# A change to a kernel

A Trainium2 kernel in Tile. Each change is traced through the code before it is run; then its result is given, and at the end why.

## The inputs

From the reference program:

~~~python
D_MODEL = 1024
BATCH = 1
SEQ = 512
DEPTH = 1
HEAD_DIM = 64
N_MOBA_HEADS = 6
N_SB_HEADS = 6
N_MEM_HEADS = 4
MOBA_WIDTH = N_MOBA_HEADS * HEAD_DIM
SB_WIDTH = N_SB_HEADS * HEAD_DIM
MEM_WIDTH = N_MEM_HEADS * HEAD_DIM
N_MEM = 256
MOBA_BLOCK = 256
MOBA_TOPK = 3
MOBA_QCHUNK = 64
SB_QBLOCK = 128
N_BUCKETS = 32
MAX_DISTANCE = 128
N_GROUPS = 4
EXPERTS_PER_GROUP = 8
N_EXPERTS = N_GROUPS * EXPERTS_PER_GROUP
EXPERT_TOPK = 2
D_EXPERT = 512
MOE_BLOCK = 256
N_BRANCH = 3
PROJ_WIDTH = 3 * MOBA_WIDTH + 3 * SB_WIDTH + MEM_WIDTH + N_BRANCH * D_MODEL
DEEPNORM_ALPHA = (2.0 * DEPTH) ** 0.25
DEEPNORM_BETA = (8.0 * DEPTH) ** -0.25
LN_EPS = 1e-5
NEG = -1e30
kernel_name = "hybrid_moba_stickbreak_memxattn_hiermoe_deepnorm"
_drawn_inputs = setup_inputs
def setup_inputs(seed: int = 0) -> dict:
    key = jax.random.key(seed)
    ks = jax.random.split(key, 20)
    f32 = jnp.float32
    L, D = DEPTH, D_MODEL
    def nrm(k, shape, scale):
        return jax.random.normal(k, shape, f32) * scale
    return {
        "x": nrm(ks[0], (BATCH, SEQ, D), 1.0),
        "mem": nrm(ks[1], (BATCH, N_MEM, D), 1.0),
        "w_in": nrm(ks[2], (L, D, PROJ_WIDTH), D ** -0.5),
        "w_mem_kv": nrm(ks[3], (L, D, 2 * MEM_WIDTH), D ** -0.5),
        "rel_bias": nrm(ks[4], (N_BUCKETS, N_MOBA_HEADS), 0.5),
        "w_br_moba": nrm(ks[5], (L, MOBA_WIDTH, D), MOBA_WIDTH ** -0.5),
        "w_br_sb": nrm(ks[6], (L, SB_WIDTH, D), SB_WIDTH ** -0.5),
        "w_br_mem": nrm(ks[7], (L, MEM_WIDTH, D), MEM_WIDTH ** -0.5),
        "w_out": nrm(ks[8], (L, D, D), D ** -0.5 * DEEPNORM_BETA),
        "ln1_g": 1.0 + nrm(ks[9], (L, D), 0.02),
        "ln1_b": nrm(ks[10], (L, D), 0.02),
        "w_router_group": nrm(ks[11], (L, D, N_GROUPS), D ** -0.5),
        "b_router_group": nrm(ks[12], (L, N_GROUPS), 0.01),
        "w_router_expert": nrm(ks[13], (L, D, N_EXPERTS), D ** -0.5),
        "b_router_expert": nrm(ks[14], (L, N_EXPERTS), 0.01),
        "w_gate": nrm(ks[15], (L, N_EXPERTS, D, D_EXPERT), D ** -0.5),
        "w_up": nrm(ks[16], (L, N_EXPERTS, D, D_EXPERT), D ** -0.5),
        "w_down": nrm(ks[17], (L, N_EXPERTS, D_EXPERT, D), D_EXPERT ** -0.5 * DEEPNORM_BETA),
        "ln2_g": 1.0 + nrm(ks[18], (L, D), 0.02),
        "ln2_b": nrm(ks[19], (L, D), 0.02),
    }
def setup_inputs(seed=0):
    import zlib
    import numpy as np
    out = dict(_drawn_inputs(seed))
    spreads = {}
    factors = {'b_router_group': 7.592, 'b_router_expert': 7.561, 'ln2_g': 2.913, 'ln2_b': 2.842}
    for name, (base, spread) in spreads.items():
        noise = np.random.default_rng([zlib.crc32(name.encode()), seed]).standard_normal(out[name].shape)
        drawn = base * np.exp(spread * noise) if base else spread * noise
        out[name] = __import__('jax').numpy.asarray(drawn.astype(out[name].dtype))
    for name, factor in factors.items():
        out[name] = (out[name] * factor).astype(out[name].dtype)
    return out
~~~

## The kernel

This version passes the check below. Parts that the changes do not touch are left out, as marked.

~~~python
import math
from contextlib import ExitStack
import numpy as np
import concourse.bass as bass
import concourse.tile as tile
from concourse import mybir
from concourse._compat import with_exitstack
from concourse.masks import make_identity
F32 = mybir.dt.float32
F32R = mybir.dt.float32r
BF16 = mybir.dt.bfloat16
I32 = mybir.dt.int32
U32 = mybir.dt.uint32
AF = mybir.ActivationFunctionType
ALU = mybir.AluOpType
AX = mybir.AxisListType
PSUM = bass.MemoryType.PSUM
DRAM = bass.MemoryType.DRAM
P = 128
S = 512
D = 1024
KT = D // P
TT = S // P
NE = 32
FE = 512
ALPHA = 2.0 ** 0.25
EPS = 1e-5
NEG = -1e30
N_EARLY = 7
WB, LOOK = 2, 1
F_M, F_A, F_B = 3.9, 3.9, 3.9
H = (slice(0, 64), slice(64, 128))
RA, RB, RC, RD = 6, 4, 4, 2
HALF = 2048
MIDP = 8
CW = 184
BIG = 8192.0
SHARED = ((1, 0), (1, 1), (2, 0), (2, 1))
XTB = 2
HTB = 1
FIRST = (2, 1)
OUT = ((0, 0), (0, 1), (1, 0), (1, 1), (2, 0), (3, 0), (2, 1), (3, 1))
ORDER = "G0 G1 T0 G2 L0 T1 G30 L1 R0 G31 A0 T2 L2 T3 R1 L3 R2 A1 R3 A2 A3"
@with_exitstack
def layer(ctx, tc, xT, xn, memT, w_qk, w_v, w_mk, w_mv, w_g, w_o, rb, oh, ln, wr, br,
          we, cst, out):
    nc = tc.nc
    ve, sc, pe, gp = nc.vector, nc.scalar, nc.tensor, nc.gpsimd
    def pool(name, bufs=1, space=None, side=None, waits=None):
        kw = dict(name=name, bufs=bufs)
        if waits is not None:
            kw["reuse_waits"] = waits
        if space is not None:
            kw["space"] = space
        if side is not None:
            kw["side"] = side
        return tc.tile_pool(**kw)
    cpool = ctx.enter_context(pool("const"))
    ident = cpool.tile([P, P], F32, name="ident")
    make_identity(nc, ident)
    sc.preload_act_table_set("natural_log_exp_and_others")
    def after(ins, first):
        tc.add_manual_dep(ins.ins, first.ins.name, mybir.DependencyInfo(mybir.DependencyClass.NoSync, mybir.DependencyReason.DATA),
                          reason="order")
    ostk = ctx.enter_context(ExitStack())
    wstk = ctx.enter_context(ExitStack())
    xstk = ctx.enter_context(ExitStack())
    pstk = ctx.enter_context(ExitStack())
    ps = pstk.enter_context(pool("ps1", space=PSUM))
    yp = wstk.enter_context(pool("yp"))
    gpool = wstk.enter_context(pool("gates"))
    wp = wstk.enter_context(pool("wp"))
    xp = xstk.enter_context(pool("xp"))
    astk = ExitStack()
    xh = xp.tile([P, KT, S], F32R, name="xh")
    xl = xp.tile([P, KT, S], F32R, name="xl")
    yh = yp.tile([P, KT, S], F32R, name="yh")
    yl = yp.tile([P, KT, S], F32R, name="yl")
    vm = xp.tile([P, 2, 256], F32, name="vm")
    km = [[xp.tile([P, 256], F32R, name=f"km{i}{j}") for j in range(2)] for i in range(2)]
    identb = cpool.tile([P, P], BF16, name="identb")
    ve.tensor_copy(identb, ident)
    maskb = cpool.tile([P, P], BF16, name="maskb")
    def split(dst_h, dst_l, src, eng=None):
        if eng is ve:
            ve.tensor_copy(dst_h, src)
        else:
            sc.copy(dst_h, src)
        (gp if eng is gp else ve).tensor_tensor(out=dst_l, in0=src, in1=dst_h.bitcast(F32), op=ALU.subtract)
    def bank(tag):
        return ps.tile([P, 512], F32, name=tag, tag=tag, bufs={"pj": 3, "z": 4, "y": 1}[tag])
    def wload(src, cols=1024, keep=None, parts=1):
        raw = wp.tile([P, 1024], F32, name="wraw", tag="wraw", bufs=3)
        if keep is not None:
            h, l = (keep.tile([P, 1024], F32R, name=f"wo{i}", tag=f"wo{i}", bufs=4) for i in "hl")
        else:
            h = wp.tile([P, 1024], F32R, name="wh", tag="wh", bufs=WB)
            l = wp.tile([P, 1024], F32R, name="wl", tag="wl", bufs=WB)
        for i in range(parts):
            r = slice(i * cols // parts, (i + 1) * cols // parts)
            jobs.last = nc.sync.dma_start(raw[:, r], src[:, r])
            split(h[:, r], l[:, r], raw[:, r], None if keep is None else gp)
        return h, l
    def mm3(o, pairs, start=True, stop=True):
        n = len(pairs)
        for i, (lh, ll, rh, rl) in enumerate(pairs):
            pe.matmul(o, lh, rh, start=start and i == 0, stop=False)
            pe.matmul(o, ll, rh, start=False, stop=False)
            pe.matmul(o, lh, rl, start=False, stop=stop and i == n - 1)
    class Jobs:
        def __init__(self):
            self.jobs, self.pos, self.gen, self.loaded = [], 0, None, {}
        def add(self, name, src, body, cols=1024):
            self.jobs.append((name, src, cols, body))
        def load(self, i, parts=1):
            if i < len(self.jobs) and i not in self.loaded:
                self.loaded[i] = wload(self.jobs[i][1], self.jobs[i][2], parts=parts)
# ... lines 118 to 130 left out
        def fill(self, us):
            while us > 0:
                c = self.step()
                if c is None:
                    return
                us -= c
        def finish(self, name):
            last = max(i for i, j in enumerate(self.jobs) if j[0] == name)
            while self.pos <= last:
                self.step()
    jobs = Jobs()
    def proj_T(rhs_h, rhs_l, n, done):
        def body(w):
            o = bank("pj")
            for k in range(0, KT, 2):
                mm3(o[:, :n], [(w[0][:, j * P:(j + 1) * P], w[1][:, j * P:(j + 1) * P], rhs_h[:, j, :], rhs_l[:, j, :])
                               for j in (k, k + 1)], start=k == 0, stop=k == KT - 2)
                yield 6 * max(n, 256) / 512 * 0.216
            done(o)
        return body
    def put_q(res):
        def done(o):
            for a in range(2):
                qh = ap.tile([P, S], F32R, name="qh", tag="qh", bufs=4)
                ql = ap.tile([P, S], F32R, name="ql", tag="ql", bufs=4)
                own, oth = H[a], H[1 - a]
                sc.mul(qh[own], o[own], 0.125)
                ve.scalar_tensor_tensor(out=ql[own], in0=o[own], scalar=0.125, in1=qh[own].bitcast(F32),
                                        op0=ALU.mult, op1=ALU.subtract)
                ve.tensor_copy(qh[oth], qh[own].bitcast(F32))
                ve.tensor_copy(ql[oth], ql[own].bitcast(F32))
                res.append((qh, ql))
        return done
    def put_k(res, n=S, dst=None):
        def done(o):
            for a in range(2):
                kk = ap.tile([P, S], F32R, name="kk", tag="kk", bufs=4) if dst is None else dst[a]
                sc.copy(kk[H[a], :n], o[H[a], :n])
                res.append(kk)
            for a in range(2):
                own, oth = H[a], H[1 - a]
                ve.tensor_tensor(out=res[a][oth, :n], in0=o[own, :n], in1=res[a][own, :n].bitcast(F32), op=ALU.subtract)
        return done
# ... lines 174 to 176 left out
            def body(w):
                for t in (2 * s, 2 * s + 1):
                    if c == 0:
                        acc[t] = bank("pj")
                    mm3(acc[t][:, :384],
                        [(xh[:, 2 * c + j, t * P:(t + 1) * P], xl[:, 2 * c + j, t * P:(t + 1) * P],
                          w[0][:, j * 384:(j + 1) * 384], w[1][:, j * 384:(j + 1) * 384]) for j in range(2)],
                        start=c == 0, stop=c == 3)
                    if c == 3:
                        sc.copy(v[:, t, :], acc[t][:, :384])
                    yield 0.98
# ... lines 188 to 191 left out
    def put_y(i, yps):
        sc.copy(yh[:, i, :], yps)
        ve.tensor_tensor(out=yl[:, i, :], in0=yps, in1=yh[:, i, :].bitcast(F32), op=ALU.subtract)
    last_exp = [None]
    class Soft:
        def __init__(self, q, k, v, vcol, ytile, i, bias):
            self.q, self.k, self.v, self.vcol, self.ytile, self.i, self.bias = q, k, v, vcol, ytile, i, bias
            self.w = 256 if bias is None else (i + 1) * P
        def scores(self):
# ... lines 201 to 203 left out
            for a in range(2):
# ... lines 205 to 207 left out
                s_ = ap.tile([P, S], F32, name="s_", tag="s_", bufs=4)
                st = ap.tile([P, 4], F32, name="st", tag="st", bufs=6)
# ... lines 210 to 218 left out
        def turn(self):
            w = self.w
            self.pT = []
            for a in range(2):
                tp = bank("z")
                for j in range(w // P):
                    pe.transpose(tp[:, j * P:(j + 1) * P], self.p[a][:, j * P:(j + 1) * P], ident)
                pT = ap.tile([P, 512], F32, name="pT", tag="pT", bufs=6)
                sc.copy(pT[:, :w], tp[:, :w])
                self.pT.append(pT)
        def values(self):
            i, n = self.i, self.w // P
            if i == 0:
                ycur[0] = bank("y")
            for j in range(n):
                for a in range(2):
                    pe.matmul(ycur[0][H[a], i * P:(i + 1) * P], self.v[:, j, self.vcol + a * 64:self.vcol + a * 64 + 64],
                              self.pT[a][:, j * P:(j + 1) * P], start=j == 0, stop=j == n - 1)
            if i == TT - 1:
                put_y(self.ytile, ycur[0])
    ycur = [None]
    pipe = []
    def advance(unit, us):
        pipe.insert(0, unit)
        if unit is not None:
            unit.scores()
        if len(pipe) > 1 and pipe[1] is not None:
            pipe[1].turn()
        if len(pipe) > 2:
            u = pipe.pop()
            if u is not None:
                u.values()
        jobs.fill(us)
    class Stick(Soft):
        def scores(self):
# ... lines 254 to 256 left out
            for a in range(2):
# ... lines 258 to 261 left out
                keep = ap.tile([P, S], F32, name="keep", tag="keep", bufs=3)
                s_ = ap.tile([P, S], F32, name="s_", tag="s_", bufs=4)
# ... lines 264 to 271 left out
    mh = mp.tile([P, KT, 256], F32R, name="mh")
    ml = mp.tile([P, KT, 256], F32R, name="ml")
    accm = {}
    def mem_v(c):
        def body(w):
            for t in range(2):
                if c == 0:
                    accm[t] = bank("pj")
                mm3(accm[t][:, :256], [(mh[:, 4 * c + j, t * P:(t + 1) * P], ml[:, 4 * c + j, t * P:(t + 1) * P],
                                        w[0][:, j * 256:(j + 1) * 256], w[1][:, j * 256:(j + 1) * 256])
                                       for j in range(4)], start=c == 0, stop=c == 1)
                if c == 1:
                    sc.copy(vm[:, t, :], accm[t][:, :256])
                yield 1.3
        return body
# ... lines 287 to 293 left out
    for c in range(2):
        raw = mp.tile([P, 1024], F32, name="mraw", tag="mraw", bufs=2)
# ... lines 296 to 304 left out
    for k2 in range(4):
        if k2 == 2:
            jobs.load(4)
        raw = mp.tile([P, 1024], F32, name="xraw", tag="xraw", bufs=4)
# ... lines 309 to 312 left out
    tmpt = mp.tile([P, P], F32, name="tmpt")
# ... lines 314 to 319 left out
    zero = ap.tile([P, S], F32, name="zero")
    ve.memset(zero, 0.0)
    va = ap.tile([P, TT, 384], F32, name="va")
    vb = ap.tile([P, TT, 384], F32, name="vb")
    gts = {}
    def add_gate(n):
        def done(o):
            t = gpool.tile([P, S], F32, name="gt", tag="gt", bufs=N_EARLY)
            after(sc.activation(out=t, in_=o, func=AF.Sigmoid), last_exp[0])
            gts[n] = t
        jobs.add(f"g{n}", w_g[n // 3 * 4 + n % 3], proj_T(xh, xl, S, done))
# ... lines 331 to 343 left out
    def bias():
        ve.memset(rbt[32:33, :], 1.0)
        sc.dma_start(rbt[0:32, :], rb)
        sc.dma_start(oht, oh)
        pb = bank("z")
        pe.matmul(pb[0:6, 0:384], rbt, oht, start=True, stop=True)
        ve.tensor_copy(vrow, pb[0:6, 0:384])
        sc.dma_start(scr, vrow)
        sc.dma_start(bh[:, :, 0:256], bass.AP(scr.tensor, scr.offset, [[1, P], [384, 6], [1, 256]]))
        sc.dma_start(far, scr[:, 382:383].rearrange("h c -> c h").to_broadcast([P, 6]))
        gp.tensor_copy(bh[:, :, 256:512], far.unsqueeze(2).to_broadcast([P, 6, 256]))
    bstk = ExitStack()
    biasp = bstk.enter_context(pool("bias", side="right"))
    bh = biasp.tile([P, 6, S], F32, name="bh")
    dp = bstk.enter_context(pool("dscr", space=DRAM))
    rbt = biasp.tile([33, 6], F32, name="rbt")
    oht = biasp.tile([33, 384], F32, name="oht")
    vrow = biasp.tile([6, 384], F32, name="vrow")
    far = biasp.tile([P, 6], F32, name="far")
    scr = dp.tile([6, 384], F32, name="scr")
# ... lines 364 to 387 left out
    x1 = x1pool.tile([P, TT, D], F32, name="x1")
    ring2 = ctx.enter_context(pool("ring2", bufs=RB, side="right", waits="tile"))
    op = ostk.enter_context(pool("outp", side="right"))
    mpool = ostk.enter_context(pool("merged", side="right"))
# ... lines 392 to 394 left out
    def add_branch(ct):
        def body(w):
            acc = gpool.tile([P, S], F32, name="macc", tag="macc", bufs=1)
            tmp = gpool.tile([P, S], F32, name="mtmp", tag="mtmp", bufs=1)
# ... lines 399 to 410 left out
            mg[ct] = (p.tile([P, S], F32R, name="mgh", tag="mgh", bufs=2),
                      p.tile([P, S], F32R, name="mgl", tag="mgl", bufs=2))
# ... lines 413 to 445 left out
    def ring():
        k = nring[0] % (RA + RB + RC + RD)
        nring[0] += 1
        if k < RB:
            return ring2.tile([P, HALF], F32, name="r2", tag="r2")
        if k < RA + RB:
            return ring1.tile([P, HALF], F32, name="r1", tag="r1")
        if k < RA + RB + RC:
            return ring3.tile([P, HALF], F32, name="r3", tag="r3")
        return ring4.tile([P, HALF], F32, name="r4", tag="r4")
    def fetch(e, j, c, t=None):
        t = ring() if t is None else t
        if isinstance(e, int):
            cuts = (0, HALF // 2, HALF) if (e, j, c) == (NE - 1, 2, 1) else (0, HALF)
            for a, b in zip(cuts, cuts[1:]):
                after(nc.sync.dma_start(t[:, a:b], we[e, j, :, c * HALF + a:c * HALF + b]), lastw[0])
        else:
            nc.sync.dma_start(t, we[bass.ds(e, 1), j].rearrange("o p f -> p (o f)")[:, c * HALF:(c + 1) * HALF])
        return t
    pieces = {}
    def weights(e, j, c):
        if (e, j, c) not in pieces:
            ahead(1)
        return pieces.pop((e, j, c))
    def pieces_of(p):
        return [(e, j, c) for j in range(3) for c in range(2) for e in (2 * p, 2 * p + 1)]
    todo = [x for p in range(16) for x in pieces_of(p)]
    todo[4:15] = todo[4:6] + todo[8:15] + todo[6:8]
    taken = [0]
    def ahead(n, ts=()):
        for i in range(n):
            e, j, c = todo[taken[0]]
            taken[0] += 1
            pieces[e, j, c] = fetch(e, j, c, ts[i] if i < len(ts) else None)
    lnb = op.tile([P, 2, D], F32, name="lnb")
    wrt = op.tile([P, KT * 40], F32, name="wrt")
    cs2 = op.tile([P, 160], F32, name="cs2")
    brt = op.tile([P, 40], F32, name="brt")
# ... lines 484 to 494 left out
    jobs.finish("g23")
    jobs.load(len(jobs.jobs) - 1)
    xstk.close()
    wo2[0] = ostk.enter_context(pool("wo2", side="right", waits="tile"))
    wo = [wload(w_o[k], keep=wo2[0]) for k in (4, 5, 6, 7)]
    jobs.finish("br7")
    lastw[0] = jobs.last
    pstk.close()
    ps = ctx.enter_context(pool("ps2", space=PSUM, waits="tile"))
    def bank3(tag):
        return ps.tile([P, 512], F32, name=tag, tag=tag, bufs={"gu": 2, "dn": 2, "xgp": 1, "ht": 1, "cb": 2}[tag])
    half = cpool.tile([P, 1], F32, name="half")
    ve.memset(half, -0.5)
    rw = op.tile([P, TT, 96], F32, name="rw")
    sm = op.tile([P, TT, 8], F32, name="sm")
    def norm(t, sm, gb, sp):
        v, x = sm[:, t, :], x1[:, t, :]
        ve.tensor_scalar(out=v[:, 2:3], in0=v[:, 0:1], scalar1=v[:, 1:2], scalar2=-1.0 / D, op0=ALU.add, op1=ALU.mult)
        sq = sp.tile([P, D], BF16, name="sq", tag="sq", bufs=1)
        sc.activation(out=sq, in_=x, func=AF.Square, bias=v[:, 2:3], accum_out=v[:, 3:4])
        ve.tensor_scalar(out=v[:, 4:5], in0=v[:, 3:4], scalar1=1.0 / D, scalar2=EPS, op0=ALU.mult, op1=ALU.add)
        gp.tensor_tensor(out=v[:, 5:6], in0=v[:, 4:5], in1=half, op=ALU.pow)
# ... lines 517 to 524 left out
    wstk.close()
    ring1 = ctx.enter_context(pool("ring1", bufs=RA, waits="tile"))
    xbp = ctx.enter_context(pool("xb", waits="tile"))
    rpool = ctx.enter_context(pool("rout", waits="tile"))
    gpool2 = ctx.enter_context(pool("slots", waits="tile"))
    cs = rpool.tile([P, CW], F32, name="cs")
    nc.sync.dma_start(cs, cst[:, 0:CW])
    nc.sync.dma_start(cs2, cst[:, CW:CW + 160])
    t = xbp.tile([P, 3 * HALF], F32, name="xb", tag="xb")
    ahead(3, [t[:, i * HALF:(i + 1) * HALF] for i in range(3)])
    ahead(RA)
    i128 = cs[:, 0:128]
    i128b = rpool.tile([P, P], BF16, name="i128b")
    ve.tensor_copy(i128b, i128)
    tok1, npair, lim, tile0 = cs[:, 128:132], cs[:, 132:148], cs[:, 148:180], cs[:, 180:184]
    trib = rpool.tile([P, P], BF16, name="trib")
    oneb = rpool.tile([P, P], BF16, name="oneb")
    ve.tensor_copy(trib, cs2[:, 0:128])
    ve.memset(oneb, 1.0)
    e64b = rpool.tile([P, NE], BF16, name="e64b")
    ve.tensor_copy(e64b, cs2[:, 128:160])
    gmx = rpool.tile([P, TT, 16, 3], F32, name="gmx")
    d0 = rpool.tile([P, TT, 2, 16], F32, name="d0")
    ab = rpool.tile([P, TT, NE], BF16, name="ab")
    wk = rpool.tile([P, TT, 2, 2], F32, name="wk")
    oh2 = rpool.tile([P, TT, 2, NE], F32, name="oh2")
    dst = rpool.tile([P, TT, 2], F32, name="dst")
    i32 = i128[:, 0:NE]
    def turn_x(t):
        xts = []
        for c in range(2):
            tp = bank3("gu")
            xt = op.tile([P, 4, P], F32, name="xt", tag="xt", bufs=XTB)
            for j in range(4):
                k = 4 * c + j
                pe.transpose(tp[:, j * P:(j + 1) * P], x1[:, t, k * P:(k + 1) * P], ident)
            sc.copy(xt.rearrange("p k t -> p (k t)"), tp)
            xts.append(xt)
        return xts
    def route(t, xts):
        lp = bank3("cb")[:, 0:40]
        for k in range(KT):
            pe.matmul(lp, xts[k // 4][:, k % 4, :], wrt[:, k * 40:(k + 1) * 40], start=k == 0, stop=k == KT - 1)
        w = rw[:, t, :]
        ix = op.tile([P, 16], U32, name="ix", tag="ix", bufs=2)
        lg, lm, mg, m8, pen = w[:, 0:40], w[:, 40:72], w[:, 72:80], w[:, 80:88], w[:, 88:92]
        a0, a1 = oh2[:, t, 0, :], oh2[:, t, 1, :]
        ve.tensor_tensor(out=lg, in0=lp, in1=brt, op=ALU.add)
        ve.max(mg, lg[:, 0:8])
        ve.max_index(ix[:, 0:8], mg, lg[:, 0:8])
        ve.tensor_scalar(out=pen, in0=i128[:, 0:4], scalar1=ix[:, 0:1], scalar2=NEG, op0=ALU.not_equal, op1=ALU.mult)
        ve.tensor_tensor(out=lm.rearrange("p (g e) -> p g e", e=8), in0=lg[:, 8:40].rearrange("p (g e) -> p g e", e=8),
                         in1=pen.unsqueeze(2).to_broadcast([P, 4, 8]), op=ALU.add)
        ve.max(m8, lm)
        ve.max_index(ix[:, 8:16], m8, lm)
        ve.tensor_scalar(out=a0, in0=i32, scalar1=ix[:, 8:9], scalar2=None, op0=ALU.is_equal)
        ve.scalar_tensor_tensor(out=ab[:, t, :], in0=i32, scalar=ix[:, 9:10], in1=a0, op0=ALU.is_equal, op1=ALU.add)
        ve.tensor_scalar(out=a1, in0=i32, scalar1=ix[:, 9:10], scalar2=None, op0=ALU.is_equal)
    def rank(t):
# ... lines 584 to 591 left out
        ve.tensor_tensor(out=c2, in0=cp, in1=lim, op=ALU.is_gt)
        ve.scalar_tensor_tensor(out=c2, in0=c2, scalar=BIG, in1=cp, op0=ALU.mult, op1=ALU.add)
        junk = op.tile([P, NE], F32, name="junk", tag="junk", bufs=1)
        for j, a in enumerate((a0, a1)):
            ve.scalar_tensor_tensor(out=junk, in0=a, scalar=1.0, in1=c2, op0=ALU.mult, op1=ALU.mult,
                                    accum_out=dst[:, t, j:j + 1])
# ... lines 598 to 601 left out
    def settle():
        lg, mg, m8 = rw[:, :, 0:4], rw[:, :, 72:80], rw[:, :, 80:88]
        q = op.tile([P, TT, 8], F32, name="rq")
        ve.tensor_tensor(out=q[:, :, 0:4], in0=lg, in1=mg[:, :, 0:1].to_broadcast([P, TT, 4]), op=ALU.subtract)
        ve.tensor_tensor(out=q[:, :, 4], in0=m8[:, :, 1], in1=m8[:, :, 0], op=ALU.subtract)
        last_act[0] = sc.activation(out=q[:, :, 0:5], in_=q[:, :, 0:5], func=AF.Exp)
        ve.tensor_reduce(out=q[:, :, 5], in_=q[:, :, 0:4], axis=AX.X, op=ALU.add)
        ve.scalar_tensor_tensor(out=q[:, :, 5], in0=q[:, :, 4], scalar=1.0, in1=q[:, :, 5], op0=ALU.add, op1=ALU.mult)
        ve.reciprocal(out=wk[:, :, 0, 0], in_=q[:, :, 5])
        ve.tensor_tensor(out=wk[:, :, 1, 0], in0=wk[:, :, 0, 0], in1=q[:, :, 4], op=ALU.mult)
        g2 = op.tile([P, 2 * TT, 2, NE], F32, name="g2", tag="sq", bufs=1)[:, 0:TT]
        ve.tensor_tensor(out=g2.rearrange("p t j e -> p (t j) e"), in0=oh2.rearrange("p t j e -> p (t j) e"),
                         in1=wk.rearrange("p t j c -> p (t j) c")[:, :, 0:1].to_broadcast([P, 2 * TT, NE]), op=ALU.mult)
        ve.tensor_tensor(out=gmx[:, :, :, 0:2], in0=g2[:, :, 0, :].rearrange("p t (a b) -> p t a b", b=2),
                         in1=g2[:, :, 1, :].rearrange("p t (a b) -> p t a b", b=2), op=ALU.add)
        ve.tensor_tensor(out=d0.rearrange("p t j a -> p (t j) a"),
                         in0=dst.rearrange("p t j -> p (t j)").unsqueeze(2).to_broadcast([P, 2 * TT, 16]),
                         in1=npair.unsqueeze(1).to_broadcast([P, 2 * TT, 16]), op=ALU.add)
    class Pair:
        def __init__(self, p):
            self.p, self.y_h, self.y_l = p, [None, None], [None, None]
        def start(self):
            if self.p < 2:
                self.sel = gpool2.tile([P, TT, P], F32, name="sel", tag="sel", bufs=2)
            else:
                self.sel = gpool2.tile([P, 2 * TT, P], BF16, name="sel", tag="sel", bufs=2)[:, 0:TT, :]
            self.xg = gpool2.tile([P, KT, P], F32, name="xg", tag="xg", bufs=2)
        def select(self, t, d=None):
            if d is None:
                d = (d0[:, t, 0, self.p:self.p + 1], d0[:, t, 1, self.p:self.p + 1])
            i = i128 if self.p < 2 else i128b
            ve.tensor_scalar(out=self.sel[:, t, :], in0=i, scalar1=d[0], scalar2=None, op0=ALU.is_equal)
            ve.scalar_tensor_tensor(out=self.sel[:, t, :], in0=i, scalar=d[1], in1=self.sel[:, t, :],
                                    op0=ALU.is_equal, op1=ALU.add)
        def gather(self, c, bank="xgp"):
            o = bank3(bank)
            for j in range(4):
                k = 4 * c + j
                if self.p < 2:
                    srcs = [(x1[:, t, k * P:(k + 1) * P], self.sel[:, t, :]) for t in range(TT)]
                else:
                    srcs = [(xb[0][:, i, t, k * P:(k + 1) * P], self.sel[:, t, :]) for t in range(TT) for i in range(3)]
                for i, (a, b) in enumerate(srcs):
                    pe.matmul(o[:, j * P:(j + 1) * P], a, b, start=i == 0, stop=i == len(srcs) - 1)
            sc.copy(self.xg[:, 4 * c:4 * c + 4, :], o.rearrange("p (k t) -> p k t", t=P))
        def info(self):
            sp = bank3("ht" if self.p == 0 else "xgp")
            for t in range(TT):
                if self.p < 2:
                    pe.matmul(sp[:, 0:3], self.sel[:, t, :], gmx[:, t, self.p, :], start=t == 0, stop=t == TT - 1)
                else:
                    for i in range(3):
                        pe.matmul(sp[:, 0:3], self.sel[:, t, :], gmb[0][:, i, t, self.p, :], start=t + i == 0,
                                  stop=t + i == TT + 1)
            si = ep.tile([P, 8], F32, name="si", tag="si", bufs=3)
            ve.tensor_copy(si[:, 0:3], sp[:, 0:3])
            ve.tensor_copy(si[H[1], 0:1], sp[H[1], 1:2])
            self.si = si
        def places(self, n=P):
            self.sT = late[0].tile([P, S], F32R, name="sT", tag="sT", bufs=1)
            spot = self.si[0:n, 4:8]
            ve.tensor_tensor(out=spot, in0=self.si[0:n, 2:3].to_broadcast([n, TT]), in1=tile0[0:n], op=ALU.subtract)
            ve.tensor_tensor(out=self.sT[0:n].rearrange("p (t i) -> p t i", i=P), op=ALU.is_equal,
                             in0=spot.unsqueeze(2).to_broadcast([n, TT, P]),
                             in1=i128[0:n].unsqueeze(1).to_broadcast([n, TT, P]))
        def room(self, c, dt=F32R):
            if dt is F32R:
                self.y_h[c] = late[0].tile([P, 512], F32R, name=f"y_h{c}", tag=f"y_h{c}", bufs=1)
            self.y_l[c] = late[0].tile([P, 512], dt, name=f"y_l{c}", tag=f"y_l{c}", bufs=1)
        def finish(self, c, o):
            if self.y_h[c] is None:
                sc.copy(self.y_l[c], o)
            else:
                split(self.y_h[c], self.y_l[c], o)
        def combine(self, ts, cs=(0, 1), sums=None, banks=("cb", "cb"), n=P):
            for t in ts:
                for c in cs:
                    o = bank3(banks[c])
                    r = slice(c * 512, (c + 1) * 512)
                    sT = self.sT[0:n, t * P:(t + 1) * P]
                    if self.y_h[c] is None:
                        pe.matmul(o, sT.bitcast(F32), self.y_l[c][0:n], start=True, stop=True)
                    else:
                        pe.matmul(o, sT, self.y_h[c][0:n], start=True, stop=False)
                        pe.matmul(o, sT, self.y_l[c][0:n], start=False, stop=True)
                    if sums is None:
                        ve.tensor_tensor(out=x1[:, t, r], in0=x1[:, t, r], in1=o, op=ALU.add)
                    else:
                        ve.scalar_tensor_tensor(out=x1[:, t, r], in0=x1[:, t, r], scalar=1.0, in1=o, op0=ALU.mult,
                                                op1=ALU.add, accum_out=sums[:, t, c:c + 1])
    xb = [None]
    def split3(c):
        r = slice(c * 512, (c + 1) * 512)
        for t in range(TT):
            d = late[0].tile([P, 512], F32, name="r3", tag=("sT", "sq")[t % 2], bufs=1)
            b = [xb[0][:, i, t, r] for i in range(3)]
            sc.copy(b[0], x1[:, t, r])
            ve.tensor_tensor(out=d, in0=x1[:, t, r], in1=b[0], op=ALU.subtract)
            sc.copy(b[1], d)
            ve.tensor_tensor(out=b[2], in0=d, in1=b[1], op=ALU.subtract)
    def split_gates():
        gmb[0] = g = late[0].tile([P, 3, TT, 16, 3], BF16, name="gmb")
        f = lambda a: a.rearrange("p t a c -> p (t a c)")
        r = late[0].tile([P, TT * 48], F32, name="gr", tag="sq", bufs=1)
        ve.tensor_copy(f(g[:, 0]), f(gmx))
        ve.tensor_tensor(out=r, in0=f(gmx), in1=f(g[:, 0]), op=ALU.subtract)
        ve.tensor_copy(f(g[:, 1]), r)
        ve.tensor_tensor(out=f(g[:, 2]), in0=r, in1=f(g[:, 1]), op=ALU.subtract)
    late, gmb = [None], [None]
    pairs = [Pair(p) for p in range(16)]
    pairs[0].start()
    first = []
    def project(t, cols=(0, 1)):
        ts = slice(t * P, (t + 1) * P)
        os_ = [bank3("dn") for c in cols]
        for ks in (range(3), range(3, 4)):
            for c, o in zip(cols, os_):
# ... lines 719 to 721 left out
        for c, o in zip(cols, os_):
            r = slice(c * 512, (c + 1) * 512)
            ve.scalar_tensor_tensor(out=x1[:, t, r], in0=x1[:, t, r], scalar=1.0, in1=o, op0=ALU.mult, op1=ALU.add,
                                    accum_out=sm[:, t, c:c + 1])
        if 1 in cols:
            norm(t, sm, lnb, op)
    def gather0(t):
        for k in range(KT):
            pe.matmul(first[k // 4][:, k % 4 * P:k % 4 * P + P], x1[:, t, k * P:(k + 1) * P], pairs[0].sel[:, t, :],
                      start=t == 0 and k % 4 == 0, stop=t == TT - 1, skip_group_check=True)
    def place(t):
        rank(t)
        pairs[0].select(t, (dst[:, t, 0:1], dst[:, t, 1:2]))
    with tc.manual_schedule(engines={mybir.EngineType.PE}):
        xt_ = {}
        for step in ORDER.split():
            t = int(step[1])
            if step[0] == "G":
# ... lines 740 to 754 left out
    def overflow_table():
        ov = late[0].tile([P, 8, NE], F32, name="ov", tag="ov", bufs=1)
        ove = late[0].tile([1, 20], F32, name="ove")
        ovi = late[0].tile([1, 20], I32, name="ovi")
        dv = late[0].tile([P, TT, 2], F32, name="dv")
        over.extend((ovi, dv))
        ovt = late[0].tile([1, 16, NE], F32, name="ovt", tag="sT", bufs=1)
        cp = bank3("ht")[:, 0:NE]
        for t in range(TT):
            pe.matmul(cp, oneb, ab[:, t, :], start=t == 0, stop=t == TT - 1)
        cnt, nb, inc, exc = (ov[:, i, :] for i in range(4))
        ve.tensor_copy(cnt, cp)
        ve.tensor_scalar(out=nb, in0=cnt, scalar1=64.5, scalar2=None, op0=ALU.is_gt)
# ... lines 768 to 770 left out
        ve.tensor_tensor_scan(out=inc, data0=ov[:, 4, :], data1=nb, initial=0.0, op0=ALU.mult, op1=ALU.add)
        ve.tensor_tensor(out=exc, in0=inc, in1=nb, op=ALU.subtract)
        ve.tensor_tensor(out=ovt, in0=ov[0:1, 2:3, :].to_broadcast([1, 16, NE]),
                         in1=i128[0:1, 0:16].unsqueeze(2).to_broadcast([1, 16, NE]), op=ALU.is_le)
        ve.tensor_reduce(out=ove[:, 0:16], in_=ovt, axis=AX.X, op=ALU.add)
        ve.tensor_scalar(out=ove[:, 0:16], in0=ove[:, 0:16], scalar1=float(NE - 1), scalar2=None, op0=ALU.min)
# ... lines 777 to 779 left out
        for t in range(TT):
            for j in range(2):
                ve.scalar_tensor_tensor(out=ov[:, 6, :], in0=oh2[:, t, j, :], scalar=1.0, in1=lim,
                                        op0=ALU.mult, op1=ALU.mult, accum_out=ov[:, 5, 16 + 2 * t + j:17 + 2 * t + j])
        ve.tensor_tensor(out=rf, in0=dst.rearrange("p a b -> p (a b)"), in1=base, op=ALU.subtract)
        ve.tensor_scalar(out=hi, in0=rf, scalar1=0.5 * BIG, scalar2=-BIG, op0=ALU.is_gt, op1=ALU.mult)
        ve.scalar_tensor_tensor(out=rf, in0=rf, scalar=63.5, in1=hi, op0=ALU.add, op1=ALU.add)
        ve.tensor_scalar(out=hi, in0=rf, scalar1=63.5, scalar2=None, op0=ALU.is_gt)
# ... lines 788 to 793 left out
        ve.tensor_scalar(out=low, in0=base, scalar1=64.0, scalar2=-64.0, op0=ALU.mult, op1=ALU.add)
        ve.tensor_tensor(out=low, in0=low, in1=rf, op=ALU.add)
        ve.tensor_scalar(out=hi, in0=hi, scalar1=0.5, scalar2=-8192.0, op0=ALU.is_lt, op1=ALU.mult)
        ve.tensor_tensor(out=dv.rearrange("p a b -> p (a b)"), in0=low, in1=hi, op=ALU.add)
    ostk.close()
    ring3 = ctx.enter_context(pool("ring3", bufs=RC, waits="tile"))
    ep = ctx.enter_context(pool("ep", side="right", waits="tile"))
    ring4 = ctx.enter_context(pool("ring4", bufs=RD, side="right", waits="tile"))
    once = ExitStack()
    oncep = once.enter_context(pool("once", side="right", waits="tile"))
    t = oncep.tile([P, 2 * HALF], F32, name="once")
    ahead(2, [t[:, 0:HALF], t[:, HALF:]])
    ahead(RC + RD)
    after(sc.preload_act_table(AF.Silu), last_act[0])
    def fold(dst, src):
        a, b = H
        lo = ep.tile([P, 512], F32, name="lo", tag="lo", bufs=1)
        sc.copy(lo[a], src[b])
        dst = lo if dst is None else dst
        ve.tensor_tensor(out=dst[a], in0=src[a], in1=lo[a], op=ALU.add)
        return dst
    def colmm(o, n, lhs, rhs):
        for k in range(n):
            pe.matmul(o[H[k % 2]], lhs(k), rhs(k), start=k < 2, stop=k >= n - 2)
    def row(tag, dt=F32):
        return ep.tile([64, 512], dt, name=tag, tag=tag, bufs=1)
    def up(p, j):
        o = bank3("gu")
        for k in range(KT):
            for q in range(2):
                if k % 4 == 0:
                    w = held[q] = weights(2 * p + q, j, k // 4)
                pe.matmul(o[H[q]], pairs[p].xg[:, k, H[q]], held[q][:, k % 4 * 512:k % 4 * 512 + 512],
                          start=k == 0, stop=k == KT - 1)
        return o
    def hidden(p, g, u):
        gs = ep.tile([P, 512], F32, name="g", tag="g", bufs=1)
        hs = ep.tile([P, 512], F32, name="u", tag="u", bufs=1)
        sc.activation(out=gs, in_=g, func=AF.Silu)
        ve.scalar_tensor_tensor(out=hs, in0=u, scalar=pairs[p].si[:, 0:1], in1=gs, op0=ALU.mult, op1=ALU.mult)
        return hs
    def turn(u, n=P):
        hp = bank3("ht")
        for k in range(4):
            pe.transpose(hp[:, k * n:(k + 1) * n], u[:, k * P:(k + 1) * P], ident[0:n, 0:n])
        hT = late[0].tile([P, 4, P], F32, name="hT", tag="hT", bufs=1)
        sc.copy(hT[:, :, 0:n], hp[:, 0:4 * n].rearrange("p (k t) -> p k t", t=n))
        return hT
    def down(p, hT, c):
        pair = pairs[p]
        pair.room(c, F32 if p == 15 and c == 1 else F32R)
        o = bank3("dn")
        w = [weights(2 * p + q, 2, c) for q in range(2)]
        for k in range(4):
            for q in range(2):
                pe.matmul(o[H[q]], hT[:, k, H[q]], w[q][:, k * 512:(k + 1) * 512], start=k == 0, stop=k == 3)
        pair.finish(c, o)
    sm2 = rpool.tile([P, TT, 8], F32, name="sm2")
    held, lnb2 = [None, None], []
    def pair_step(p):
        g = up(p, 0)
        if p > 0:
            pairs[p - 1].combine((0,))
            pairs[p - 1].combine((1,), banks=("dn", "dn"))
        u = up(p, 1)
        hs = hidden(p, g, u)
        if p == 0:
            once.close()
            late[0] = ctx.enter_context(pool("late", side="right", waits="tile"))
            split_gates()
        else:
            pairs[p - 1].combine((2,))
            pairs[p - 1].combine((3,), banks=("dn", "dn"))
        if p < 15:
            pairs[p + 1].gather(0)
        hT = turn(hs)
        if p < 15:
            pairs[p + 1].gather(1, "cb")
            pairs[p + 1].info()
        for c in range(2):
            down(p, hT, c)
        if p == 0:
            xb[0] = xbp.tile([P, 3, TT, D], BF16, name="xb", tag="xb")
            split3(0)
            split3(1)
            for t in range(TT):
                sc.mul(x1[:, t, :], x1[:, t, :], ALPHA)
        if p == 1:
            overflow_table()
        if p != MIDP:
            pairs[p].places()
        if p == 15:
            lnt = ring().rearrange("p (a b) -> p a b", b=D)
            lnb2.append(lnt)
            for i in range(2):
                nc.sync.dma_start(lnt[:, i, :], ln[2 + i:3 + i, :].to_broadcast([P, D]))
    def last_sums(c):
        for t in range(TT):
            v, r = sm2[:, t, :], slice(c * 512, (c + 1) * 512)
            pairs[15].combine((t,), (c,), sm2, (("cb", "cb", "xgp", "ht")[t], ("gu", "gu", "cb", "cb")[t]))
            sq = late[0].tile([P, 512], BF16, name="sq2", tag="sq", bufs=1)
            sc.activation(out=sq, in_=x1[:, t, r], func=AF.Square, bias=v[:, 0:1], scale=-0.5 * D,
                          accum_out=v[:, 3 + c:4 + c])
    def last_norm(gb):
        def inner(t, halves=(0, 1)):
            for i in halves:
                h = slice(i * 512, (i + 1) * 512)
                ve.scalar_tensor_tensor(out=x1[:, t, h], in0=x1[:, t, h], scalar=sm2[:, t, 5:6], in1=gb[:, 0, h],
                                        op0=ALU.add, op1=ALU.mult)
        def outer(t, halves=(0, 1)):
            for i in halves:
                h = slice(i * 512, (i + 1) * 512)
                x, rs = x1[:, t, h], sm2[:, t, 7:8]
                if (t, i) in SHARED:
                    sc.mul(x, x, rs)
                    gp.tensor_tensor(out=x, in0=x, in1=gb[:, 1, h], op=ALU.add)
                else:
                    ve.scalar_tensor_tensor(out=x, in0=x, scalar=rs, in1=gb[:, 1, h], op0=ALU.mult, op1=ALU.add)
        def variance():
            v = [sm2[:, :, i] for i in range(8)]
            ve.scalar_tensor_tensor(out=v[3], in0=v[3], scalar=EPS * D ** 3 / 4.0, in1=v[4], op0=ALU.add, op1=ALU.add)
            ve.scalar_tensor_tensor(out=v[3], in0=v[3], scalar=4.0 / D ** 3, in1=v[6], op0=ALU.mult, op1=ALU.subtract)
            gp.tensor_tensor(out=v[7], in0=v[3], in1=half.to_broadcast([P, TT]), op=ALU.pow)
        m, d = sm2[:, :, 5], sm2[:, :, 6]
        ve.tensor_tensor(out=m, in0=sm2[:, :, 0], in1=sm2[:, :, 1], op=ALU.add)
        ve.tensor_scalar(out=m, in0=m, scalar1=-1.0 / D, scalar2=None, op0=ALU.mult)
        ve.scalar_tensor_tensor(out=d, in0=sm2[:, :, 0], scalar=2.0 / D, in1=m, op0=ALU.mult, op1=ALU.add)
        ve.tensor_tensor(out=d, in0=d, in1=d, op=ALU.mult)
# ... lines 922 to 933 left out
        for t, i in OUT:
            h = slice(i * 512, (i + 1) * 512)
            nc.sync.dma_start(out[t * P:(t + 1) * P, h], x1[:, t, h])
    def choose(p):
        pairs[p].start()
        for t in range(TT):
            pairs[p].select(t)
    def steps(ps):
        for p in ps:
            if p + 1 < 16:
                choose(p + 1)
            pair_step(p)
    with tc.manual_schedule(engines={mybir.EngineType.PE}):
        pairs[0].info()
        steps(range(MIDP + 1))
    ahead(RA + RB + RC + RD - 2)
    ovi, dv = over
    nov = nc.values_load(ovi[0:1, 16:17], min_val=0, max_val=16)
    with tc.For_i(0, nov, 1) as i:
        e = nc.sync.value_load(ovi[0:1, bass.ds(i, 1)], min_val=0, max_val=NE - 1)
        pair = Pair(0)
        sel = gpool2.tile([P, 2, TT, 64], F32, name="sel_o", tag="sel", bufs=2)
        selb = gpool2.tile([P, 4 * TT, 64], BF16, name="selb_o", tag="sel", bufs=2)[:, 0:TT, :]
        for t in range(TT):
            for j in range(2):
                ve.tensor_scalar(out=sel[:, j, t, :], in0=i128[:, 0:64], scalar1=dv[:, t, j:j + 1], scalar2=None,
                                 op0=ALU.is_equal)
        ve.tensor_tensor(out=selb, in0=sel[:, 0], in1=sel[:, 1], op=ALU.add)
        ve.tensor_scalar(out=dv, in0=dv, scalar1=-64.0, scalar2=None, op0=ALU.add)
        sp = bank3("ht")
        for t in range(TT):
            for j in range(2):
                pe.matmul(sp[0:64, 0:2], sel[:, j, t, :], wk[:, t, j, :], start=t + j == 0, stop=t + j == TT)
        pair.si = ep.tile([P, 8], F32, name="si", tag="si", bufs=3)
        ve.tensor_copy(pair.si[0:64, 0:1], sp[0:64, 0:1])
        ve.tensor_copy(pair.si[0:64, 2:3], sp[0:64, 1:2])
        pair.xg = gpool2.tile([P, KT, P], F32, name="xg", tag="xg", bufs=2)
        o = bank3("xgp")
        for k in range(KT):
            for t in range(TT):
                for j in range(3):
                    pe.matmul(o[:, k * 64:(k + 1) * 64], xb[0][:, j, t, k * P:(k + 1) * P], selb[:, t, :],
                              start=t + j == 0, stop=t + j == TT + 1)
        sc.copy(pair.xg[:, :, 0:64], o.rearrange("p (k t) -> p k t", t=64))
        room = [ring(), ring()]
        def up1(j, t):
            w = [fetch(e, j, c, room[c]) for c in range(2)]
            o = bank3("gu")
            colmm(o, KT, lambda k: pair.xg[:, k, 0:64], lambda k: w[k // 4][:, k % 4 * 512:k % 4 * 512 + 512])
            return fold(t, o)
        g = up1(0, row("g"))
        u = up1(1, late[0].tile([64, 512], F32, name="uo", tag="sq", bufs=1))
        sc.activation(out=g, in_=g, func=AF.Silu)
        ve.scalar_tensor_tensor(out=u, in0=u, scalar=pair.si[0:64, 0:1], in1=g, op0=ALU.mult, op1=ALU.mult)
        hT = turn(u, 64)
        pair.places(64)
        for c in range(2):
            w = fetch(e, 2, c, room[c])
            o = bank3("dn")
            colmm(o, 4, lambda k: hT[:, k, 0:64], lambda k: w[:, k * 512:(k + 1) * 512])
            y = fold(None, o)
            pair.y_h[c] = ep.tile([P, 512], F32R, name="y_ho", tag="g", bufs=1)
            pair.y_l[c] = late[0].tile([P, 512], F32R, name="y_lo", tag="sq", bufs=1)
            split(pair.y_h[c][0:64], pair.y_l[c][0:64], y[0:64])
            pair.combine(range(TT), (c,), n=64)
    with tc.manual_schedule(engines={mybir.EngineType.PE}):
        pairs[MIDP].places()
        steps(range(MIDP + 1, 16))
    with tc.manual_schedule(engines={mybir.EngineType.PE, mybir.EngineType.DVE, mybir.EngineType.Activation, mybir.EngineType.Pool,
                                     mybir.EngineType.SP}):
# ... lines 1004 to 1006 left out
_ORDER = ["xT", "xn", "memT", "w_qk", "w_v", "w_mk", "w_mv", "w_g", "w_o", "rb", "oh", "ln", "wr", "br", "we", "cst"]
# ... lines 1008 to 1011 left out
    def kp(a):
        return a.reshape(8,128,-1).transpose(1,0,2)
# ... lines 1014 to 1067 left out
def kernel(**inputs):
# ... lines 1069 to 1075 left out
    for name in _ORDER:
        a = laid[name]
        arrays[f"in_{name}_dram"] = a
        args.append(nc.dram_tensor(f"in_{name}_dram", a.shape, _mybir.dt.from_np(a.dtype), kind="ExternalInput").ap())
    args.append(nc.dram_tensor("out_0_dram", (S, D), F32, kind="ExternalOutput").ap())
# ... lines 1081 to 1085 left out
~~~

## The check

Each version is built for the chip and then run in the instruction-level simulator with its race detector on. The run must end, and the outputs must be finite and agree with the reference within bounds. A version can fail by a data race, a semaphore race, a deadlock, NaN or inf, wrong values, a read of memory that it has not written, or a refusal by the build. The simulator fills memory that was never written with NaN and refuses most reads of bytes that still belong to an earlier tile. Tile gives a tile its slot at its first write; tiles of one tag take their slots in the order in which the code first writes them, while other ready work may be reordered; a deadlock over slots is found when the kernel is built.

## Change 1, to the kernel above

~~~diff
--- before.py
+++ after.py
@@ -30,7 +30,7 @@
 WB, LOOK = 2, 1
 F_M, F_A, F_B = 3.9, 3.9, 3.9
 H = (slice(0, 64), slice(64, 128))
-RA, RB, RC, RD = 6, 4, 4, 2
+RA, RB, RC, RD = 5, 4, 3, 1
 HALF = 2048
 MIDP = 8
 CW = 184
@@ -530,13 +530,16 @@
     cs = rpool.tile([P, CW], F32, name="cs")
     nc.sync.dma_start(cs, cst[:, 0:CW])
     nc.sync.dma_start(cs2, cst[:, CW:CW + 160])
-    t = xbp.tile([P, 3 * HALF], F32, name="xb", tag="xb")
-    ahead(3, [t[:, i * HALF:(i + 1) * HALF] for i in range(3)])
+    t = xbp.tile([P, 4 * HALF], F32, name="xb", tag="xb")
+    ahead(4, [t[:, i * HALF:(i + 1) * HALF] for i in range(4)])
     ahead(RA)
     i128 = cs[:, 0:128]
     i128b = rpool.tile([P, P], BF16, name="i128b")
     ve.tensor_copy(i128b, i128)
     tok1, npair, lim, tile0 = cs[:, 128:132], cs[:, 132:148], cs[:, 148:180], cs[:, 180:184]
+    i256 = rpool.tile([P, 256], F32, name="i256")
+    ve.tensor_copy(i256[:, 0:P], i128)
+    ve.tensor_scalar(out=i256[:, P:2 * P], in0=i128, scalar1=float(P), scalar2=None, op0=ALU.add)
     trib = rpool.tile([P, P], BF16, name="trib")
     oneb = rpool.tile([P, P], BF16, name="oneb")
     ve.tensor_copy(trib, cs2[:, 0:128])
@@ -623,9 +626,11 @@
         def start(self):
             if self.p < 2:
                 self.sel = gpool2.tile([P, TT, P], F32, name="sel", tag="sel", bufs=2)
+                self.xg = (gpool2.tile([P, KT, P], F32, name="xg0", tag="xg0", bufs=1) if self.p == 0 else
+                           quadp[0].tile([P, KT, 2 * P], F32, name="xg", tag="xg", bufs=2)[:, :, 0:P])
             else:
                 self.sel = gpool2.tile([P, 2 * TT, P], BF16, name="sel", tag="sel", bufs=2)[:, 0:TT, :]
-            self.xg = gpool2.tile([P, KT, P], F32, name="xg", tag="xg", bufs=2)
+                self.xg = quads[self.p // 2].xg[:, :, self.p % 2 * P:self.p % 2 * P + P]
         def select(self, t, d=None):
             if d is None:
                 d = (d0[:, t, 0, self.p:self.p + 1], d0[:, t, 1, self.p:self.p + 1])
@@ -637,10 +642,7 @@
             o = bank3(bank)
             for j in range(4):
                 k = 4 * c + j
-                if self.p < 2:
-                    srcs = [(x1[:, t, k * P:(k + 1) * P], self.sel[:, t, :]) for t in range(TT)]
-                else:
-                    srcs = [(xb[0][:, i, t, k * P:(k + 1) * P], self.sel[:, t, :]) for t in range(TT) for i in range(3)]
+                srcs = [(x1[:, t, k * P:(k + 1) * P], self.sel[:, t, :]) for t in range(TT)]
                 for i, (a, b) in enumerate(srcs):
                     pe.matmul(o[:, j * P:(j + 1) * P], a, b, start=i == 0, stop=i == len(srcs) - 1)
             sc.copy(self.xg[:, 4 * c:4 * c + 4, :], o.rearrange("p (k t) -> p k t", t=P))
@@ -690,15 +692,31 @@
                         ve.scalar_tensor_tensor(out=x1[:, t, r], in0=x1[:, t, r], scalar=1.0, in1=o, op0=ALU.mult,
                                                 op1=ALU.add, accum_out=sums[:, t, c:c + 1])
     xb = [None]
-    def split3(c):
+    def split2(c):
         r = slice(c * 512, (c + 1) * 512)
         for t in range(TT):
-            d = late[0].tile([P, 512], F32, name="r3", tag=("sT", "sq")[t % 2], bufs=1)
-            b = [xb[0][:, i, t, r] for i in range(3)]
-            sc.copy(b[0], x1[:, t, r])
-            ve.tensor_tensor(out=d, in0=x1[:, t, r], in1=b[0], op=ALU.subtract)
-            sc.copy(b[1], d)
-            ve.tensor_tensor(out=b[2], in0=d, in1=b[1], op=ALU.subtract)
+            split(xb[0][:, 0, t, r], xb[0][:, 1, t, r], x1[:, t, r])
+    class Quad:
+        def __init__(self, m):
+            self.m = m
+        def start(self):
+            self.sel = quadp[0].tile([P, TT, 2 * P], F32R, name="selq", tag="selq", bufs=1)
+            self.xg = quadp[0].tile([P, KT, 2 * P], F32, name="xg", tag="xg", bufs=2)
+            for t in range(TT):
+                d = [d0[:, t, j, 2 * self.m:2 * self.m + 1] for j in range(2)]
+                ve.tensor_scalar(out=self.sel[:, t, :], in0=i256, scalar1=d[0], scalar2=None, op0=ALU.is_equal)
+                ve.scalar_tensor_tensor(out=self.sel[:, t, :], in0=i256, scalar=d[1], in1=self.sel[:, t, :].bitcast(F32),
+                                        op0=ALU.is_equal, op1=ALU.add)
+        def gather(self, i, bank):
+            o = bank3(bank)
+            for j in range(2):
+                k = 2 * i + j
+                for t in range(TT):
+                    for part in range(2):
+                        pe.matmul(o[:, j * 256:(j + 1) * 256], xb[0][:, part, t, k * P:(k + 1) * P], self.sel[:, t, :],
+                                  start=t + part == 0, stop=t + part == TT)
+            sc.copy(self.xg[:, 2 * i:2 * i + 2, :], o.rearrange("p (k t) -> p k t", t=256))
+    quadp, quads = [], [Quad(m) for m in range(8)]
     def split_gates():
         gmb[0] = g = late[0].tile([P, 3, TT, 16, 3], BF16, name="gmb")
         f = lambda a: a.rearrange("p t a c -> p (t a c)")
@@ -797,6 +815,7 @@
         ve.tensor_tensor(out=dv.rearrange("p a b -> p (a b)"), in0=low, in1=hi, op=ALU.add)
     ostk.close()
     ring3 = ctx.enter_context(pool("ring3", bufs=RC, waits="tile"))
+    quadp.append(ctx.enter_context(pool("quad", waits="tile")))
     ep = ctx.enter_context(pool("ep", side="right", waits="tile"))
     ring4 = ctx.enter_context(pool("ring4", bufs=RD, side="right", waits="tile"))
     once = ExitStack()
@@ -807,7 +826,7 @@
     after(sc.preload_act_table(AF.Silu), last_act[0])
     def fold(dst, src):
         a, b = H
-        lo = ep.tile([P, 512], F32, name="lo", tag="lo", bufs=1)
+        lo = ep.tile([P, 512], F32, name="lo", tag="u", bufs=1)
         sc.copy(lo[a], src[b])
         dst = lo if dst is None else dst
         ve.tensor_tensor(out=dst[a], in0=src[a], in1=lo[a], op=ALU.add)
@@ -864,18 +883,26 @@
         else:
             pairs[p - 1].combine((2,))
             pairs[p - 1].combine((3,), banks=("dn", "dn"))
+        units = []
+        if p == 0:
+            units = [(pairs[1], 0), (pairs[1], 1)]
+        elif p < 14:
+            units = [(quads[p // 2 + 1], i) for i in (range(4) if p == 1 else range(2) if p % 2 == 0 else range(2, 4))]
+        n = (len(units) + 1) // 2
+        for i, (of, u) in enumerate(units):
+            if i == n:
+                hT = turn(hs)
+            of.gather(u, ("xgp", "cb")[i % 2])
+        if p >= 14:
+            hT = turn(hs)
         if p < 15:
-            pairs[p + 1].gather(0)
-        hT = turn(hs)
-        if p < 15:
-            pairs[p + 1].gather(1, "cb")
             pairs[p + 1].info()
         for c in range(2):
             down(p, hT, c)
         if p == 0:
-            xb[0] = xbp.tile([P, 3, TT, D], BF16, name="xb", tag="xb")
-            split3(0)
-            split3(1)
+            xb[0] = xbp.tile([P, 2, TT, D], F32R, name="xb", tag="xb")
+            split2(0)
+            split2(1)
             for t in range(TT):
                 sc.mul(x1[:, t, :], x1[:, t, :], ALPHA)
         if p == 1:
@@ -940,6 +967,8 @@
             pairs[p].select(t)
     def steps(ps):
         for p in ps:
+            if p == 1 or p in range(2, 14, 2):
+                quads[p // 2 + 1].start()
             if p + 1 < 16:
                 choose(p + 1)
             pair_step(p)
@@ -953,7 +982,7 @@
         e = nc.sync.value_load(ovi[0:1, bass.ds(i, 1)], min_val=0, max_val=NE - 1)
         pair = Pair(0)
         sel = gpool2.tile([P, 2, TT, 64], F32, name="sel_o", tag="sel", bufs=2)
-        selb = gpool2.tile([P, 4 * TT, 64], BF16, name="selb_o", tag="sel", bufs=2)[:, 0:TT, :]
+        selb = quadp[0].tile([P, TT, 64], F32R, name="selb_o", tag="selq", bufs=1)
         for t in range(TT):
             for j in range(2):
                 ve.tensor_scalar(out=sel[:, j, t, :], in0=i128[:, 0:64], scalar1=dv[:, t, j:j + 1], scalar2=None,
@@ -967,13 +996,13 @@
         pair.si = ep.tile([P, 8], F32, name="si", tag="si", bufs=3)
         ve.tensor_copy(pair.si[0:64, 0:1], sp[0:64, 0:1])
         ve.tensor_copy(pair.si[0:64, 2:3], sp[0:64, 1:2])
-        pair.xg = gpool2.tile([P, KT, P], F32, name="xg", tag="xg", bufs=2)
+        pair.xg = gpool2.tile([P, KT, P], F32, name="xg0", tag="xg0", bufs=1)
         o = bank3("xgp")
         for k in range(KT):
             for t in range(TT):
-                for j in range(3):
+                for j in range(2):
                     pe.matmul(o[:, k * 64:(k + 1) * 64], xb[0][:, j, t, k * P:(k + 1) * P], selb[:, t, :],
-                              start=t + j == 0, stop=t + j == TT + 1)
+                              start=t + j == 0, stop=t + j == TT)
         sc.copy(pair.xg[:, :, 0:64], o.rearrange("p (k t) -> p k t", t=64))
         room = [ring(), ring()]
         def up1(j, t):
~~~

### Trace

1. Hunks in order.
- `RA, RB, RC, RD = 5, 4, 3, 1`: the weight ring falls from 16 to 13 slots of 8192 bytes.
- First `xb` tile grows to `4 * HALF`; `ahead(4, ...)`; new `i256` in `rpool`.
- `Pair.start`: pair 0 uses tag `xg0`, pair 1 half of a `quadp` `xg` tile, and later pairs a half of `quads[p // 2].xg`.
- `Pair.gather` keeps only the `x1` source.
- `split3` becomes `split2`; new class `Quad` with tags `selq` (bufs=1) and `xg` (bufs=2), gathering 256 columns per matmul.
- New left pool `quad` after `ring3`; `lo` moves to tag `u`.
- `pair_step` uses `units`, banks `xgp` and `cb`; `xb[0]` becomes `[P, 2, TT, D]` F32R.
- `steps` starts the quads.
- Overflow loop: `selb` moves to tag `selq`, `pair.xg` to `xg0`, and the gather runs over two parts.

2. Ring and `todo`. Does the permutation still put the right pieces in the temporary buffers? `todo[4:15]` holds original pieces 4, 5, 8 to 14, 6, 7. The comprehension in `pieces_of(0)` gives 4 to 7 as j=1 and 8 to 11 as j=2. If four pieces went to `ring2` first (that call is left out), `xb` takes 4, 5, 8, 9, `ring1` takes 10 to 14, and `once` takes 6, 7. The `xb` pieces serve `up(0, 1)` and `down(0, ·)`, both written before `xb[0] = xbp.tile(...)`. Pieces 6 and 7 are used in `up(0, 1)`, before `once.close()`. The split of 4 plus 5 replaces 3 plus 6, so nine pieces are still taken there.

3. Ring around the loop. After pair 8, 108 pieces are taken. `ahead(RA + RB + RC + RD - 2)` takes 11 more and `room` takes two, 13 altogether, which matches the slots. Those 11 tiles live until pair 9, and the two `room` slots previously held pieces of pair 8, already consumed. The last ring use, `lnt`, is 2048 columns and follows the final weights. No circular wait arises from the ring.

4. Space, in bytes per partition. Ring: −24576. `xb`: 24576 to 32768, +8192. `i256`: +1024. `slots`: `xg` 8192 becomes `xg0` 4096, −4096. `quad`: `selq` 4·256·4 = 4096 plus two `xg` of 8·256·4 = 8192, +20480. `lo`: −2048. The sum is −1024. Before `ostk.close()` it is −8192 + 8192 + 1024 − 4096 = −3072. Each stage needs no more than before.

5. Who writes `i256`, and with what? `ve.tensor_copy(i256[:, 0:P], i128)` and the addition of 128 cover all 256 columns before any `Quad.start`. The Vector engine writes F32R `self.sel` and reads it back through `bitcast(F32)`, with SBUF operands starting at the same partition. Values 0 and 1 are exact. `xb[0]` and `self.sel` are both F32R at the matmul, so operand dtypes agree.

6. Quad gather accumulation. For i=0, j=0 the k is 0, and t, part run (0,0) to (3,1). `start=t + part == 0` holds at (0,0) only, and `stop=t + part == TT` at 4, which only (3,1) gives. j=1 opens a second group in columns 256:512 of the same bank. The Trainium skill's PSUM page says a start clears bits of the whole bank, not data. Group j=0 has already finished, so it loses nothing. The same holds for i=3, k=6 and 7. Output is 512 fp32, one bank. `rearrange("p (k t) -> p k t", t=256)` gives [P,2,256], equal to the destination slice.

7. Pair scheduling names. At p=1 `quads[1].start()` comes before `choose(2)`, which reads `quads[1].xg`. At p=2 quad 2 starts, and `choose(4)` at p=3 reads it. At p=12 quad 7 starts, and pairs 14 and 15 read it. `quads[0]` is not needed, because pairs 0 and 1 take other branches. `pairs[0].start()` runs before `quadp` is filled, but its conditional picks `gpool2`.

8. `hT` in `pair_step`. At p=0 two units give n=1, so `turn(hs)` runs at i=1. At p=1 four units give n=2. At p=2 to 13, n=1. At p=14 and 15 the explicit `if p >= 14` runs it. The inner name `u` is rebound only after `hidden(p, g, u)`. `hT` is always set once before `down`.

9. `xg` slots. Order: pair 1, quad 1, quad 2, quad 3. Quad 2 is first written in p=2, after `up(1, ·)` finished with pair 1's tile. Quad 3 is first written in p=4, after `up(3, ·)` released quad 1. During the loop, quads 4 and 5 hold both slots, but the loop uses `xg0`, last read by pair 0. That tag gives no cycle.

10. `selq` slots, bufs=1, first trips. Quad 1's `sel` is written at p=1 and all four gathers are in p=1. Quad 2's is written at p=2, read at p=2 with i=0, 1 and at p=3 with i=2, 3. Quad 3's first write waits for p=3's gathers, which precede it on the PE stream. One slot suffices for quads among themselves.

11. `selq` at the middle. Is a quad's selector still live when the overflow loop begins? `MIDP = 8`, so `steps(range(MIDP + 1))` ends with p=8. There `p in range(2, 14, 2)` is true and `quads[5].start()` writes `selq`. In `pair_step(8)`, p is even, so `units` is `range(2)` of `quads[8 // 2 + 1]`, quad 5: only k=0 to 3 are gathered. The rest, `range(2, 4)` of `quads[9 // 2 + 1]`, again quad 5, is issued in `pair_step(9)`. That is in `steps(range(MIDP + 1, 16))`, after the loop, under a manual PE order.

12. Inside `tc.For_i(0, nov, 1)` stands `selb = quadp[0].tile([P, TT, 64], F32R, name="selb_o", tag="selq", bufs=1)`. Its first write is `ve.tensor_tensor(out=selb, ...)`. It needs the only `selq` slot, still owned by quad 5's `sel`. That slot is released after the matmuls of `quads[5].gather(2, ...)` and `gather(3, ...)`, which come after the loop. The loop's body cannot complete without `selb`, since its matmuls read `selb[:, t, :]`. So the loop waits for the later PE work, and that work waits for the loop.

13. Could the count `nov` being zero hide it? The body is scheduled at build whatever `nov` is, and a slot deadlock is found there. Could another schedule move the gathers up? They are written after the `For_i` block, and their `xgp` and `cb` tiles are first written after the loop's tiles of those tags, which take their slots in that order; nothing printed lets them cross the loop.

14. Other tags in the loop. `sel` has bufs=2; pair 9's `sel` was last read by `pairs[9].info()` in `pair_step(8)`, so a slot is free. `lo` under tag `u`: at the first fold, `hs` of pair 8 is already transposed. The second `lo` follows the first's add, and `y` is split before the next fold. The loop's gather stops at t=3, j=1, which is correct for two parts. No second fault appears here.

15. Weighing. Space, dtypes, accumulation flags and ring counts hold. The one fault is certain on every schedule: `selb_o` asks for the single `selq` slot while quad 5's selector has readers after the loop. It is met at build, before any value is computed. The forecast is a slot deadlock.

Verdict before the run: it deadlocks (chance of passing: 4 in 100).

### Result

The version deadlocked.

~~~text
DeadlockException: Deadlock detected!
Tile selb_o_6062 (needed by I-6040, BassTileLoopBlock from kernel.py::981) is waiting for a slot of tag 'selq' of pool 'quad' (bufs=1); all of that tag's slots are held by selq_5805.
Tile r4_6448 (needed by I-6449, InstDMACopy from kernel.py::461) is waiting for a slot of tag 'r4' (without tag= or offset=, a tile's tag is its name) of pool 'ring4' (bufs=1); all of that tag's slots are held by r4_6006.
Tile r2_6451 (needed by I-6452, InstDMACopy from kernel.py::461) is waiting for a slot of tag 'r2' (without tag= or offset=, a tile's tag is its name) of pool 'ring2' (bufs=4); all of that tag's slots are held by r2_6008, r2_6010, r2_6012, r2_6014.
Tile r1_6492 (needed by I-6493, InstDMACopy from kernel.py::461) is waiting for a slot of tag 'r1' (without tag= or offset=, a tile's tag is its name) of pool 'ring1' (bufs=5); all of that tag's slots are held by r1_6016, r1_6018, r1_6020, r1_6022, r1_6024.
If the tiles on a line above must be live at the same time, raise bufs= for their tag or give some of them another tag.
  line 1110, in kernel: with _tile.TileContext(nc) as tc:
~~~

## Trying a fix

Steps 11 and 12 of the trace found this: selb_o_6062 is the loop's `selb`, and selq_5805 is quad 5's selector, holding `bufs=1`. The r4, r2 and r1 lines follow from the blocked loop. `selb` needs storage without readers after the loop: tag `sel`, as before.

~~~diff
--- before.py
+++ after.py
@@ -983,5 +983,5 @@
         pair = Pair(0)
         sel = gpool2.tile([P, 2, TT, 64], F32, name="sel_o", tag="sel", bufs=2)
-        selb = quadp[0].tile([P, TT, 64], F32R, name="selb_o", tag="selq", bufs=1)
+        selb = gpool2.tile([P, 2 * TT, 64], F32R, name="selb_o", tag="sel", bufs=2)[:, 0:TT, :]
         for t in range(TT):
             for j in range(2):
~~~

Pairs 8 and 9 finish with their `sel` tiles in `info()`, before the loop, so `sel_o` and `selb` can take both slots. The new tile is 2·4·64·4 = 2048 bytes, the size of the tag's slot, so space is unchanged. A second `selq` buffer would add 4096 bytes where step 4 shows 1024 saved. Thirteen ring slots cover eleven pieces and `room`. The remaining risk is a fault after the loop or in the values, which this build never reached. Chance of passing: 83 in 100.

The patched version passed the check.

The run confirms that `selb` under tag `sel` builds and that the checked outputs agree with the reference; the patched version was not run on a chip. The patch cures the fault for the check. It gives up one line of the change, the move of `selb` into `quadp`. The quads, the split of quad 5 around the loop and the two-part F32R gather stay. The printed text does not give `nov` for the drawn inputs, so it does not show whether the run entered the loop body that the patch edits; the build places that body in either case.

## Why change 1 failed

A slot stays taken until the last use of its tile, and a loop body is placed as one block. A tile first written in that block therefore cannot wait for a slot whose owner still has uses that must come after the block. The rule comes from the build's message and the code.

Before the change, `selb` took tag `sel`. Pair 9 used its `sel` tile for the last time in `gather` and `info` of `pair_step(8)`, so no selector was live across the loop.

On a chip. The build stops while the instructions are being ordered, so no program exists and nothing reaches a chip.

The trace in hindsight. The forecast was right, for the right cause. Steps 11 and 12 decided it, and they hold. Recounted: 13 ring slots, 108 pieces after pair 8, 11 prefetched, and a space change of −1024 bytes. Step 2 rested on a left-out call when it put the first four pieces in `ring2`. Step 13's claim that the block is placed whatever `nov` is agrees with the build-time message. Step 10 puts quad 3's first write on the PE stream, which is wrong: that write is a `ve.tensor_scalar` on the Vector engine, and it waits for the slot that the gathers of p=3 release.

To carry over. When a loop body takes a tag that is also used outside, count the earlier tiles of that tag that still have uses after the loop, and check that slots are left over for the tiles that the body takes. Where work is grouped over two iterations and the loop falls between the two, the group's tiles belong in that count.
